# A change to a kernel

A Trainium2 kernel in Tile. Each change is traced through the code before it is run; then its result is given, and at the end why.

## The inputs

From the reference program:

~~~python
D_MODEL = 1024
BATCH = 1
SEQ = 1024
DEPTH = 1
DEC_BATCH = 1
DEC_SEQ = 32
PAST_LEN = 512
CHUNK = 64
RET_HEADS = 4
RET_DK = 128
RET_DV = 128
SB_HEADS = 8
SB_DH = 64
SB_BLOCK = 128
MIX_WIDTH = RET_HEADS * RET_DV + SB_HEADS * SB_DH
N_MEM = 256
MEM_HEADS = 4
MEM_DH = D_MODEL // MEM_HEADS
D_FF = 2816
CONV_W = 3
ROPE_BASE = 10000.0
LN_EPS = 1e-5
RMS_EPS = 1e-6
DN_ALPHA = (2.0 * DEPTH) ** 0.25
DN_BETA = (8.0 * DEPTH) ** -0.25
IN_SIZES = (RET_HEADS * RET_DK, RET_HEADS * RET_DK, RET_HEADS * RET_DV, RET_HEADS * RET_DV,
            SB_HEADS * SB_DH, SB_HEADS * SB_DH, SB_HEADS * SB_DH)
IN_WIDTH = sum(IN_SIZES)
IN_SPLITS = tuple(int(s) for s in np.cumsum(IN_SIZES)[:-1])
kernel_name = "retention_stickbreaking_hybrid_stream_step"
_first_inputs = setup_inputs
_narrow_inputs = setup_inputs
~~~

The reference program's inputs, by name, type and shape:

~~~text
x_prompt: float32 [1, 1024, 1024]
x_sample: float32 [1, 32, 1024]
cache_sb_k: float32 [1, 1, 8, 512, 64]
cache_sb_v: float32 [1, 1, 8, 512, 64]
state_ret: float32 [1, 1, 4, 128, 128]
state_ffn_conv: float32 [1, 1, 2, 5632]
cache_mem_k: float32 [1, 1, 4, 256, 256]
cache_mem_v: float32 [1, 1, 4, 256, 256]
mem_prompt: float32 [1, 256, 1024]
w_in: float32 [1, 1024, 3584]
w_o: float32 [1, 1024, 1024]
ln1_g: float32 [1, 1024]
ln1_b: float32 [1, 1024]
w_q_mem: float32 [1, 1024, 1024]
w_k_mem: float32 [1, 1024, 1024]
w_v_mem: float32 [1, 1024, 1024]
w_o_mem: float32 [1, 1024, 1024]
ln2_g: float32 [1, 1024]
ln2_b: float32 [1, 1024]
w_up: float32 [1, 1024, 5632]
conv_w: float32 [1, 3, 5632]
conv_b: float32 [1, 5632]
w_down: float32 [1, 2816, 1024]
ln3_g: float32 [1, 1024]
ln3_b: float32 [1, 1024]
~~~

## The kernel

This version passes the check below.

~~~python
import math
from contextlib import ExitStack
import numpy as np
import concourse.bass as bass
import concourse.tile as tile
from concourse import mybir
from concourse._compat import with_exitstack
F32 = mybir.dt.float32
F32R = mybir.dt.float32r
AF = mybir.ActivationFunctionType
ALU = mybir.AluOpType
PSUM = bass.MemoryType.PSUM
D = 1024
KT = 8
NP = 1024
NS = 32
NT = NP + NS
NCH = 3
CWS = (384, 384, 288)
CO = (0, 384, 768)
RH = 4
SBH = 8
SDH = 64
PAST = 512
NMEM = 256
MH = 4
MDH = 256
DFF = 2816
NF = DFF // 128
LN_EPS = 1e-5
RMS_EPS = 1e-6
ALPHA = 2.0 ** 0.25
C_COS, C_SIN, C_QD, C_KD, C_MASK, C_INV, C_VAL, C_ID = 0, 576, 1152, 1156, 1160, 1288, 1320, 1352
C_W = 1480
GAMMA = [1.0 - 2.0 ** (-5.0 - h) for h in range(RH)]
def constants():
    pos = np.zeros((128, 9))
    p = np.arange(128)
    for t in range(8):
        pos[:, t] = 128 * t + p
    pos[:, 8] = PAST + p
    inv = (10000.0 ** (-np.arange(64) / 64.0)).astype(np.float32)
    ang = (pos.astype(np.float32)[:, :, None] * inv[None, None, :]).astype(np.float64)
    c = np.zeros((128, C_W), np.float64)
    c[:, C_COS:C_COS + 576] = np.cos(ang).reshape(128, 576)
    c[:, C_SIN:C_SIN + 576] = np.sin(ang).reshape(128, 576)
    for h in range(RH):
        c[:, C_QD + h] = GAMMA[h] ** (p + 1.0)
        c[:, C_KD + h] = GAMMA[h] ** (-(p + 1.0)) * 128.0 ** -0.5
    c[:, C_MASK:C_MASK + 128] = p[None, :] >= p[:, None]
    c[:, C_ID:C_ID + 128] = np.eye(128)
    q = p % 32
    s = np.arange(32)
    c[:, C_INV:C_INV + 32] = s[None, :] >= q[:, None]
    c[:, C_VAL:C_VAL + 32] = s[None, :] < q[:, None]
    return c.astype(np.float32)
@with_exitstack
def trunk(ctx: ExitStack, tc: tile.TileContext, I, O):
    nc = tc.nc
    ET = ctx.enter_context
    dma = nc.sync.dma_start
    dma_out = nc.sync.dma_start
    def pool(name, space=None, side=None):
        kw = {"space": space} if space is not None else {}
        if side:
            kw["side"] = side
        return tc.tile_pool(name=name, bufs=1, reuse_waits="tile", **kw)
    dr = ET(tc.tile_pool(name="dr", bufs=1, space=bass.MemoryType.DRAM))
    qT_s = dr.tile([512, NT], F32, name="qT_s")
    mix_s = dr.tile([8, 128, KT, 128], F32, name="mix_s")
    mixs_s = dr.tile([128, KT, NS], F32, name="mixs_s")
    o_s = dr.tile([8, 128, KT, 128], F32, name="o_s")
    os_s = dr.tile([128, KT, NS], F32, name="os_s")
    x1_s = dr.tile([NT, D], F32, name="x1_s")
    x2_s = dr.tile([NT, D], F32, name="x2_s")
    cpool = ET(tc.tile_pool(name="cpool", bufs=1))
    wp = ET(tc.tile_pool(name="wp", bufs=9))
    rawp = ET(tc.tile_pool(name="rawp", bufs=4))
    xa = ET(tc.tile_pool(name="xa", bufs=1))
    ident = cpool.tile([128, 128], F32, name="ident")
    mhalf = cpool.tile([128, 1], F32, name="mhalf")
    nc.gpsimd.memset(mhalf, -0.5)
    def raw_tile(shape, name):
        return rawp.tile(shape, F32, name=name, tag="raw")
    def split(raw, hi, lo):
        nc.scalar.copy(hi, raw)
        nc.vector.tensor_tensor(out=lo, in0=raw, in1=hi.bitcast(F32), op=ALU.subtract)
    def load_w(src, shape, name):
        raw = raw_tile(shape, "r" + name)
        dma(out=raw, in_=src)
        hi = wp.tile(shape, F32R, name=name + "h", tag="w")
        lo = wp.tile(shape, F32R, name=name + "l", tag="w")
        split(raw, hi, lo)
        return hi, lo
    def rsqrt(out, var, eps):
        nc.gpsimd.tensor_scalar(out=out, in0=var, scalar1=eps, scalar2=None, op0=ALU.add)
        nc.gpsimd.tensor_tensor(out=out, in0=out, in1=mhalf[:out.shape[0]], op=ALU.pow)
    def mm(out, lhsT, rhs, start, stop):
        nc.tensor.matmul(out, lhsT, rhs, start=start, stop=stop)
    def activations(name):
        return [xa.tile([128, KT, 2, w], F32R, name=f"{name}{c}", tag=f"xc{c}") for c, w in enumerate(CWS)]
    def weave(main, side):
        tm, ts = sum(c for c, _ in main), sum(c for c, _ in side)
        side, dm, ds = list(side), 0.0, 0.0
        for c, f in main:
            f()
            dm += c
            while side and ds + 0.5 * side[0][0] <= dm / tm * ts:
                ds += side[0][0]
                side.pop(0)[1]()
        for _, f in side:
            f()
    PARTS = ((0, 3), (3, 6), (6, 8))
    def feat_chunk(acc, wh, wl, X, ks=(0, KT)):
        for k in range(*ks):
            xh, xl = X(k)
            mm(acc, wh[:, k], xh, k == 0, False)
            mm(acc, wh[:, k], xl, False, False)
            mm(acc, wl[:, k], xh, False, k == KT - 1)
    def chunk_of(XC, c):
        return lambda k: (XC[c][:, k, 0], XC[c][:, k, 1])
    def fold_sample(out, acc):
        nc.scalar.copy(out, acc[32:64, :out.shape[1]])
        nc.vector.tensor_tensor(out=out, in0=acc[0:32, :out.shape[1]], in1=out, op=ALU.add)
    ps = ET(tc.tile_pool(name="ps", bufs=2, space=PSUM))
    turns = [0]
    def bank(tag, name, shape=(128, 512)):
        return ps.tile(list(shape), F32, name=name, tag=tag)
    def acc_tile():
        turns[0] += 1
        return bank("pa" if turns[0] % 2 else "pb", "acc")
    RP = ExitStack()
    rp_ = RP.enter_context(pool("rp", side="right"))
    SBP = ExitStack()
    sb = SBP.enter_context(pool("sb"))
    def acc1():
        return bank("pa", "acc1")
    def tr_tile():
        return bank("pc", "tr")
    XC = activations("x")
    def load_x(c, js=range(4)):
        for j in js:
            raw = sb.tile([128, 2, CWS[c]], F32, name=f"rx{c}_{j}", tag="fb"[j % 2], bufs=2)
            dma(out=raw, in_=I[f"xT{c}"][:, 2 * j:2 * j + 2])
            split(raw, XC[c][:, 2 * j:2 * j + 2, 0], XC[c][:, 2 * j:2 * j + 2, 1])
    def qk_chunk(m, w, c):
        st = {}
        def part(p):
            if p == 0:
                st["acc"] = acc1()
            acc = st["acc"]
            feat_chunk(acc[:, :CWS[c]], w[m][0], w[m][1], chunk_of(XC, c), PARTS[p])
            if p == 2:
                ev = rp_.tile([128, 512], F32, name="ev", tag="ev", bufs=2)
                nc.scalar.copy(ev[:, :CWS[c]], acc[:, :CWS[c]])
                dst = qT_s if m < 4 else O["kT"]
                dma_out(out=dst[128 * (m % 4):128 * (m % 4) + 128, CO[c]:CO[c] + CWS[c]], in_=ev[:, :CWS[c]])
        return [(len(range(*PARTS[p])) * 3 * CWS[c] * 0.00042, lambda p=p: part(p)) for p in range(3)]
    first = {}
    raw = raw_tile([128, KT, 128], "rwqk0")
    first[0] = tuple(wp.tile([128, KT, 128], F32R, name="wqk0" + x, tag="w") for x in "hl")
    for j in range(4):
        ks = slice(2 * j, 2 * j + 2)
        dma(out=raw[:, ks], in_=I["wqk"][0, :, ks])
        split(raw[:, ks], first[0][0][:, ks], first[0][1][:, ks])
        load_x(0, (j,))
    first[4] = load_w(I["wqk"][4], [128, KT, 128], "wqk4")
    first[1] = load_w(I["wqk"][1], [128, KT, 128], "wqk1")
    load_x(1)
    first[5] = load_w(I["wqk"][5], [128, KT, 128], "wqk5")
    load_x(2)
    for c in range(NCH):
        for m in (0, 4, 1, 5):
            for _, f in qk_chunk(m, first, c):
                f()
    cst = rp_.tile([128, C_ID], F32, name="cst")
    dma(out=cst, in_=I["consts"][:, 0:C_ID])
    dma(out=ident, in_=I["consts"][:, C_ID:C_ID + 128])
    xs = rp_.tile([128, KT, 64], F32R, name="xs")
    nc.gpsimd.tensor_copy(out=xs.rearrange("p k (a b) -> p k a b", a=2), in_=XC[2][:, :, :, 256:288].bitcast(F32))
    def token_tile(acc, W, t, ks=(0, KT)):
        for k in range(*ks):
            wh, wl = (x[:, k % 2] for x in W[k // 2])
            if t < 8:
                xc, sl = XC[t // 3], slice(128 * (t % 3), 128 * (t % 3) + 128)
                mm(acc, xc[:, k, 0, sl], wh, k == 0, False)
                mm(acc, xc[:, k, 0, sl], wl, False, False)
                mm(acc, xc[:, k, 1, sl], wh, False, k == KT - 1)
            else:
                mm(acc[:64], xs[:, k], wh, k == 0, False)
                mm(acc[:64], xs[:, k], wl, False, k == KT - 1)
    Wv = [load_w(I["wv"][u], [128, 2, 512], f"wv{u}") for u in range(4)]
    for t in range(9):
        acc = acc1()
        token_tile(acc, Wv, t)
        n = 128 if t < 8 else NS
        ev = rp_.tile([128, 512], F32, name="ev", tag="ev", bufs=2)
        if t < 8:
            nc.scalar.copy(ev, acc)
        else:
            fold_sample(ev[:NS], acc)
        dma_out(out=O["v"][128 * t:128 * t + n], in_=ev[:n])
    def retention_weights(h):
        return [load_w(I["wret"][h, u], [128, 2, 512], f"wr{h}_{u}") for u in range(4)]
    RW, RS = {}, {}
    def retention_tile(h, t):
        n = 128 if t < 8 else NS
        st = {}
        def load():
            if t == 8:
                RW[h] = retention_weights(h)
                RS[h, 8] = rp_.tile([128, 128], F32, name="S0", tag="S0", bufs=1)
                dma(out=RS[h, 8], in_=I["state_ret"][h])
        def part(p):
            if p == 0:
                st["acc"] = acc1()
            token_tile(st["acc"], RW[h], t, PARTS[p])
        def post():
            if t < 8:
                src = st["acc"]
            else:
                src = rp_.tile([128, 512], F32, name="ev", tag="ev", bufs=2)
                fold_sample(src[:NS], st["acc"])
            cosb = cst[:n, C_COS + 64 * t:C_COS + 64 * t + 64].unsqueeze(1).broadcast_to([n, 2, 64])
            sinb = cst[:n, C_SIN + 64 * t:C_SIN + 64 * t + 64].unsqueeze(1).broadcast_to([n, 2, 64])
            ra = rp_.tile([128, 2, 2, 64], F32, name="ra", tag="ra", bufs=2)
            rb = rp_.tile([128, 2, 2, 64], F32, name="rb", tag="rb", bufs=1)
            for i, cc in ((0, C_QD), (1, C_KD)):
                v_in = src[:n, 128 * i:128 * i + 128].rearrange("p (a b) -> p a b", a=2)
                sc = cst[:n, cc + h:cc + h + 1]
                nc.vector.scalar_tensor_tensor(out=ra[:n, i], in0=v_in, scalar=sc, in1=cosb,
                                               op0=ALU.mult, op1=ALU.mult)
                nc.vector.scalar_tensor_tensor(out=rb[:n, i], in0=v_in, scalar=sc, in1=sinb,
                                               op0=ALU.mult, op1=ALU.mult)
            sg = rp_.tile([128, 128], F32, name="sg", tag="sg", bufs=2)
            nc.scalar.activation(sg[:n], src[:n, 384:512], AF.Sigmoid)
            vr = rp_.tile([128, 128], F32, name="vr", tag="vr", bufs=2)
            nc.scalar.copy(vr[:n], src[:n, 256:384])
            nc.vector.scalar_tensor_tensor(out=sg[:n], in0=src[:n, 384:512], scalar=math.sqrt(128.0), in1=sg[:n],
                                           op0=ALU.mult, op1=ALU.mult)
            nc.gpsimd.tensor_tensor(out=ra[:n, :, 0], in0=ra[:n, :, 0], in1=rb[:n, :, 1], op=ALU.subtract)
            nc.gpsimd.tensor_tensor(out=ra[:n, :, 1], in0=ra[:n, :, 1], in1=rb[:n, :, 0], op=ALU.add)
            st.update(vr=vr, sg=sg, q=ra[:n, 0].rearrange("p a b -> p (a b)"), k=ra[:n, 1].rearrange("p a b -> p (a b)"))
        def turn():
            tr = tr_tile()
            nc.tensor.transpose(tr[:, 0:n], st["q"], ident[:n, :n])
            nc.tensor.transpose(tr[:, 128:128 + n], st["k"], ident[:n, :n])
            qk = rp_.tile([128, 2, 128], F32, name="qk", tag="qk", bufs=2)
            nc.scalar.copy(qk[:, :, :n], tr[:, 0:256].rearrange("p (a b) -> p a b", a=2)[:, :, :n])
            st.update(qT=qk[:, 0, :n], kT=qk[:, 1, :n])
        def scores():
            rp = bank("pd", "rps")
            mm(rp[:n, 0:n], st["kT"], st["qT"], True, True)
            sm = rp_.tile([128, 128], F32, name="sm", tag="sm", bufs=1)
            nc.vector.tensor_tensor(out=sm[:n, :n], in0=rp[:n, 0:n], in1=cst[:n, C_MASK:C_MASK + n], op=ALU.mult)
            st.update(rp=rp, sm=sm)
        def mix():
            S = RS.get((h, t))
            rp, sm, vr, sg = st["rp"], st["sm"], st["vr"], st["sg"]
            mm(rp[:n, 128:256], sm[:n, :n], vr[:n], True, S is None)
            if S is not None:
                mm(rp[:n, 128:256], st["qT"], S, False, True)
            mm(rp[:, 256:384], st["k"], vr[:n], True, True)
            sq = rp_.tile([128, 128], F32, name="sq", tag="sq", bufs=1)
            ss = rp_.tile([128, 1], F32, name="ss", tag="ss", bufs=2)
            nc.scalar.activation(sq[:n], rp[:n, 128:256], AF.Square, accum_out=ss[:n])
            nc.vector.tensor_tensor(out=sg[:n], in0=rp[:n, 128:256], in1=sg[:n], op=ALU.mult)
            cdec = GAMMA[h] ** n
            S_new = rp_.tile([128, 128], F32, name="S", tag="S", bufs=2)
            if S is None:
                nc.vector.tensor_scalar(out=S_new, in0=rp[:, 256:384], scalar1=cdec, scalar2=None, op0=ALU.mult)
            else:
                nc.gpsimd.tensor_scalar(out=S, in0=S, scalar1=cdec, scalar2=None, op0=ALU.mult)
                nc.vector.scalar_tensor_tensor(out=S_new, in0=rp[:, 256:384], scalar=cdec, in1=S,
                                               op0=ALU.mult, op1=ALU.add)
            RS[h, t + 1] = S_new
            if t >= 7:
                dma_out(out=O["st_p" if t == 7 else "st_s"][h], in_=S_new)
            rsqrt(ss[:n], ss[:n], 128.0 * RMS_EPS)
            nc.scalar.activation(sg[:n], sg[:n], AF.Copy, scale=ss[:n])
        def store():
            tr2 = tr_tile()
            nc.tensor.transpose(tr2[:, 0:n], st["sg"][:n], ident[:n, :n])
            ro = rp_.tile([128, 128], F32, name="ro", tag="ro", bufs=2)
            nc.scalar.copy(ro[:, :n], tr2[:, 0:n])
            dma_out(out=mix_s[t, :, h] if t < 8 else mixs_s[:, h], in_=ro[:, :n])
        return dict(load=load, part=part, post=post, turn=turn, scores=scores, mix=mix, store=store, n=n)
    def retention_steps(tiles):
        T = [retention_tile(h, t) for h, t in tiles]
        N = len(T)
        out = []
        get = lambda i: T[i] if 0 <= i < N else None
        for i in range(N + 2):
            cur, one, two = get(i), get(i - 1), get(i - 2)
            def step(p, cur=cur, one=one, two=two):
                if p == 0:
                    if cur:
                        cur["load"]()
                        cur["part"](0)
                    if two:
                        two["mix"]()
                elif p == 1:
                    if cur:
                        cur["part"](1)
                    if one:
                        one["turn"]()
                    if two:
                        two["store"]()
                else:
                    if cur:
                        cur["part"](2)
                        cur["post"]()
                    if one:
                        one["scores"]()
            for p in range(3):
                out.append((2.0 if cur else 0.4, lambda p=p, step=step: step(p)))
        return out
    def z_tile():
        return bank("pb", "z")
    def pv_tile():
        return bank("pd", "pv")
    def fold_o(pv, e, w):
        ot = sb.tile([128, 256], F32, name="ot", tag="ot", bufs=2)
        sl = slice(64 * e, 64 * e + 64)
        nc.scalar.copy(ot[sl, :w], pv[64:128, :w])
        nc.vector.tensor_tensor(out=ot[sl, :w], in0=pv[0:64, :w], in1=ot[sl, :w], op=ALU.add)
        return ot[sl, :w]
    def dup_load(raw, src):
        dma(out=raw[0:64], in_=src)
        dma(out=raw[64:128], in_=src)
    def stick_head(hd):
        m, e = hd // 2, hd % 2
        rows = slice(64 * hd, 64 * hd + 64)
        H, F, AT = {}, {}, {}
        def prepare():
            qr = raw_tile([128, NP], f"qr{hd}")
            dup_load(qr, qT_s[rows, 0:NP])
            kr = raw_tile([128, NP], f"kr{hd}")
            dup_load(kr, O["kT"][rows, 0:NP])
            vr = raw_tile([128, 8, 64], f"vr{hd}")
            dma(out=vr, in_=O["v"][0:NP, rows].rearrange("(t p) d -> p t d", p=128))
            q = sb.tile([128, NP], F32R, name="sq_", tag="sbq", bufs=2)
            nc.scalar.copy(q, qr)
            nc.vector.tensor_tensor(out=q[64:128], in0=qr[64:128], in1=q[64:128].bitcast(F32), op=ALU.subtract)
            kh = sb.tile([128, 1088], F32R, name="kh", tag="kst", bufs=3)
            kl = sb.tile([128, 1088], F32R, name="kl", tag="kst", bufs=3)
            split(kr, kh[:, :NP], kl[:, :NP])
            v = sb.tile([128, 10, 128], F32R, name="v", tag="sbv", bufs=2)
            split(vr, v[:, 0:8, 0:64], v[:, 0:8, 64:128])
            H.update(q=q, kh=kh, kl=kl, v=v)
        def score(i):
            q, kh, kl = H["q"], H["kh"], H["kl"]
            w = 128 * (i + 1)
            npc = (w + 511) // 512
            pw = max(w // npc, 256)
            f = sb.tile([128, NP], F32, name="f", tag="f", bufs=2)
            b = sb.tile([128, NP], F32, name="b", tag="b", bufs=2)
            for pc in range(npc - 1, -1, -1):
                z = z_tile()
                c0 = pc * pw
                c1 = min(c0 + pw, w)
                mm(z[:, :pw], q[:, 128 * i:128 * i + 128], kh[:, c0:c0 + pw], True, False)
                mm(z[:, :pw], q[:, 128 * i:128 * i + 128], kl[:, c0:c0 + pw], False, True)
                nc.scalar.activation(f[:, c0:c1], z[:, :c1 - c0], AF.Sigmoid, scale=-0.125)
                nc.scalar.activation(b[:, c0:c1], z[:, :c1 - c0], AF.Sigmoid, scale=0.125)
            dg = slice(128 * i, w)
            nc.gpsimd.affine_select(out=f[:, dg], in_=f[:, dg], pattern=[[-1, 128]], compare_op=ALU.is_gt,
                                    fill=1.0, base=0, channel_multiplier=1)
            nc.gpsimd.affine_select(out=b[:, dg], in_=b[:, dg], pattern=[[-1, 128]], compare_op=ALU.is_gt,
                                    fill=0.0, base=0, channel_multiplier=1)
            nc.vector.tensor_tensor_scan(out=f[:, :w][:, ::-1], data0=f[:, :w][:, ::-1], data1=f[:, :w][:, ::-1],
                                         initial=1.0, op0=ALU.mult, op1=ALU.bypass)
            nc.vector.tensor_tensor(out=b[:, :w - 1], in0=b[:, :w - 1], in1=f[:, 1:w], op=ALU.mult)
            F[i] = b
        def turn(i, g):
            half = i % 2
            if half == 0 and g == 0:
                for gg in range((i + 5) // 4):
                    AT[gg] = tuple(sb.tile([128, 4, 256], F32R, name=x, tag="at", bufs=4) for x in ("ath", "atl"))
                jz = i + 1
                for x in AT[jz // 4]:
                    nc.gpsimd.memset(x[:, jz % 4, 0:128].bitcast(F32), 0.0)
            j0, j1 = 4 * g, min(4 * g + 4, i + 1)
            tr = tr_tile()
            for j in range(j0, j1):
                nc.tensor.transpose(tr[:, 128 * (j - j0):128 * (j - j0) + 128], F[i][:, 128 * j:128 * j + 128], ident)
            src = tr[:, :128 * (j1 - j0)].rearrange("p (a b) -> p a b", b=128)
            ah, al = AT[g]
            dsl = slice(128 * half, 128 * half + 128)
            split(src, ah[:, 0:j1 - j0, dsl], al[:, 0:j1 - j0, dsl])
        def value(i):
            pv = pv_tile()
            for j in range(i + 1):
                ah, al = AT[j // 4]
                mm(pv[:, :256], H["v"][:, j], ah[:, j % 4], j == 0, False)
                mm(pv[:, :256], H["v"][:, j], al[:, j % 4], False, j == i)
            o = fold_o(pv, e, 256)
            dma_out(out=mix_s[i - 1:i + 1, 64 * e:64 * e + 64, 4 + m].rearrange("t p c -> p t c"),
                    in_=o.rearrange("p (t c) -> p t c", t=2))
        blocks = []
        for i in range(8):
            tv = [(0.7 * min(4, i + 1 - 4 * g), lambda i=i, g=g: turn(i, g)) for g in range((i + 4) // 4)]
            if i % 2:
                tv.append((0.25 * (i + 1), lambda i=i: value(i)))
            blocks.append(((0.6 * (i + 1), lambda i=i: score(i)), tv))
        return (2.0, prepare), blocks
    NK = PAST + NS
    def stick_sample(m):
        H = {}
        def prepare():
            kr = raw_tile([128, 2, NK], f"ckr{m}")
            for half in range(2):
                hs = slice(64 * half, 64 * half + 64)
                dma(out=kr[hs, :, 0:PAST], in_=I["ck"][m])
                dma(out=kr[hs, :, PAST:NK], in_=O["kT"][128 * m:128 * m + 128, NP:NT].rearrange("(e d) t -> d e t", e=2))
            qr = sb.tile([128, 2, NS], F32, name="qrs", tag="qrs", bufs=1)
            for half in range(2):
                dma(out=qr[64 * half:64 * half + 64], in_=qT_s[128 * m:128 * m + 128, NP:NT].rearrange("(e d) t -> d e t", e=2))
            vr = raw_tile([128, 5, 2, 64], f"cvr{m}")
            dma(out=vr[:, 0:4].rearrange("p t e d -> p t (e d)"), in_=I["cv"][m])
            dma(out=vr[:NS, 4].rearrange("p e d -> p (e d)"), in_=O["v"][NP:NT, 128 * m:128 * m + 128])
            kh = sb.tile([128, 2, NK], F32R, name="kh", tag="kst", bufs=3)
            kl = sb.tile([128, 2, NK], F32R, name="kl", tag="kst", bufs=3)
            split(kr, kh, kl)
            v = sb.tile([128, 5, 2, 128], F32R, name="v", tag="sbv", bufs=2)
            split(vr[:, 0:4], v[:, 0:4, :, 0:64], v[:, 0:4, :, 64:128])
            split(vr[:NS, 4], v[:NS, 4, :, 0:64], v[:NS, 4, :, 64:128])
            q = sb.tile([128, 2, 64], F32R, name="qs", tag="qs", bufs=1)
            nc.gpsimd.memset(q.bitcast(F32), 0.0)
            for e in range(2):
                qe = q[:, e, 32 * e:32 * e + 32]
                nc.scalar.copy(qe, qr[:, e])
                nc.vector.tensor_tensor(out=qe[64:128], in0=qr[64:128, e], in1=qe[64:128].bitcast(F32), op=ALU.subtract)
            H.update(kh=kh, kl=kl, v=v, q=q)
        def score():
            q, kh, kl = H["q"], H["kh"], H["kl"]
            f = sb.tile([128, NP], F32, name="f", tag="f", bufs=2)
            b = sb.tile([128, NP], F32, name="b", tag="b", bufs=2)
            for c0, cw in ((0, PAST), (PAST, NS)):
                z = z_tile()
                for e in range(2):
                    mm(z[:64, :cw], q[:, e], kh[:, e, c0:c0 + cw], e == 0, False)
                    mm(z[:64, :cw], q[:, e], kl[:, e, c0:c0 + cw], False, e == 1)
                nc.scalar.activation(f[:64, c0:c0 + cw], z[:64, :cw], AF.Sigmoid, scale=-0.125)
                nc.scalar.activation(b[:64, c0:c0 + cw], z[:64, :cw], AF.Sigmoid, scale=0.125)
            nc.vector.tensor_tensor(out=f[:64, PAST:NK], in0=f[:64, PAST:NK], in1=cst[:64, C_INV:C_INV + 32], op=ALU.max)
            nc.gpsimd.tensor_tensor(out=b[:64, PAST:NK], in0=b[:64, PAST:NK], in1=cst[:64, C_VAL:C_VAL + 32], op=ALU.mult)
            nc.vector.tensor_tensor_scan(out=f[:64, :NK][:, ::-1], data0=f[:64, :NK][:, ::-1], data1=f[:64, :NK][:, ::-1],
                                         initial=1.0, op0=ALU.mult, op1=ALU.bypass)
            nc.vector.tensor_tensor(out=b[:64, :NK - 1], in0=b[:64, :NK - 1], in1=f[:64, 1:NK], op=ALU.mult)
            H["b"] = b
        def turn():
            b = H["b"]
            tr = tr_tile()
            ah = sb.tile([128, 5, 64], F32R, name="ath", tag="at", bufs=4)
            al = sb.tile([128, 5, 64], F32R, name="atl", tag="at", bufs=4)
            for j in range(5):
                cw = 128 if j < 4 else NS
                nc.tensor.transpose(tr[:cw, 64 * j:64 * j + 64], b[:64, 128 * j:128 * j + cw], ident[:64, :64])
            split(tr[:, 0:256].rearrange("p (a b) -> p a b", b=64), ah[:, 0:4], al[:, 0:4])
            split(tr[:NS, 256:320], ah[:NS, 4], al[:NS, 4])
            H.update(ah=ah, al=al)
        def value():
            v, ah, al = H["v"], H["ah"], H["al"]
            pv = pv_tile()
            for j in range(5):
                n = 128 if j < 4 else NS
                vj = v[:n, j].rearrange("p e d -> p (e d)")
                mm(pv[:64, :256], ah[:n, j], vj, j == 0, False)
                mm(pv[:64, :256], al[:n, j], vj, False, j == 4)
            o = sb.tile([NS, 2, 64], F32, name="os", tag="os", bufs=1)
            for e in range(2):
                rows = slice(32 * e, 32 * e + 32)
                nc.scalar.copy(o[:, e], pv[rows, 128 * e + 64:128 * e + 128])
                nc.vector.tensor_tensor(out=o[:, e], in0=pv[rows, 128 * e:128 * e + 64], in1=o[:, e], op=ALU.add)
            H["o"] = o
        def store():
            tr = tr_tile()
            nc.tensor.transpose(tr[:, :NS], H["o"].rearrange("p e d -> p (e d)"), ident[:NS, :NS])
            ot = sb.tile([128, 256], F32, name="ot", tag="ot", bufs=2)
            nc.scalar.copy(ot[:, :NS], tr[:, :NS])
            dma_out(out=mixs_s[:, 4 + m], in_=ot[:, :NS])
        return (2.0, prepare), [((2.5, score), [(1.5, turn), (1.5, value), (0.3, store)])]
    def stick_steps():
        jobs = []
        for m in range(4):
            jobs += [stick_head(2 * m), stick_head(2 * m + 1), stick_sample(m)]
        out = [jobs[0][0]]
        pending = []
        for n, (_, blocks) in enumerate(jobs):
            for i, (score, rest) in enumerate(blocks):
                out.append(score)
                out += pending
                pending = rest
                if i == max(0, len(blocks) - 4) and n + 1 < len(jobs):
                    out.append(jobs[n + 1][0])
        return out + pending
    QW = {}
    def load_qk(m):
        QW[m] = load_w(I["wqk"][m], [128, KT, 128], f"wqk{m}")
    main = []
    for m in (2, 6, 3, 7):
        main.append((0.01, lambda m=m: load_qk(m)))
        for c in range(NCH):
            main += qk_chunk(m, QW, c)
    ret = retention_steps([(h, t) for h in range(RH) for t in (8, 0, 1, 2, 3, 4, 5, 6, 7)])
    NEND = 3 * 31
    weave(main + ret[:NEND], stick_steps())
    SBP.close()
    a8 = ET(tc.tile_pool(name="a8", bufs=8, reuse_waits="tile"))
    def load_wo(src, name, k, in_w=False):
        if in_w:
            return load_w(src[128 * k:128 * k + 128], [128, D], f"{name}{k}")
        raw = raw_tile([128, D], f"r{name}{k}")
        dma(out=raw, in_=src[128 * k:128 * k + 128])
        w = a8.tile([128, 2, D], F32R, name=f"{name}{k}", tag="a8")
        split(raw, w[:, 0], w[:, 1])
        return w[:, 0], w[:, 1]
    WO = [load_wo(I["wo"], "wo", k) for k in range(KT)]
    for _, f in ret[NEND:]:
        f()
    RP.close()
    def layer_norm(p, r, n, g, b, out, junk=None, halves=1):
        rs = p.tile([128, 1], F32, name="rs", tag="rs", bufs=3)
        if junk is None:
            st = p.tile([128, 2, 6], F32, name="st", tag="st", bufs=3)
            for s in range(2):
                nc.vector.bn_stats(out=st[:n, s], in_=r[:n, 512 * s:512 * s + 512])
            mv = p.tile([128, 2], F32, name="mv", tag="mv", bufs=3)
            nc.vector.bn_aggr(out=mv[:n], in_=st[:n])
            shift, op = mv[:n, 0:1], ALU.subtract
            rsqrt(rs[:n], mv[:n, 1:2], LN_EPS)
        else:
            mv = p.tile([128, 2], F32, name="mv", tag="mv", bufs=3)
            nc.scalar.activation(junk[:n, :D], r[:n], AF.Copy, scale=-1.0 / D, accum_out=mv[:n, 0:1])
            shift, op = mv[:n, 0:1], ALU.add
            nc.scalar.activation(junk[:n, :D], r[:n], AF.Square, bias=shift, accum_out=mv[:n, 1:2])
            nc.gpsimd.tensor_scalar(out=mv[:n, 1:2], in0=mv[:n, 1:2], scalar1=1.0 / D, scalar2=None, op0=ALU.mult)
            rsqrt(rs[:n], mv[:n, 1:2], LN_EPS)
        nc.vector.scalar_tensor_tensor(out=r[:n], in0=r[:n], scalar=shift, in1=g[:n], op0=op, op1=ALU.mult)
        for s in range(halves):
            cs = slice(D // halves * s, D // halves * (s + 1))
            nc.vector.scalar_tensor_tensor(out=out[:n, cs], in0=r[:n, cs], scalar=rs[:n], in1=b[:n, cs],
                                           op0=ALU.mult, op1=ALU.add)
    def load_gb(t, i):
        for j, nm in enumerate(("g", "b")):
            dma(out=t[:, j], in_=I[f"ln{i}_{nm}"].partition_broadcast(128))
        return t[:, 0], t[:, 1]
    def out_proj(p, W, src, src_s, resid, lni, XT, x_out, m_slot):
        g, b = load_gb(p.tile([128, 2, D], F32, name="gb"), lni)
        def transposes(t, n, r):
            off = 128 * (t % 3) if t < 8 else 256
            dst = XT[min(t // 3, 2)]
            for gq in range(2):
                tr = bank("pc", "trx", (128, 4, 128))
                for j in range(4):
                    k = 4 * gq + j
                    nc.tensor.transpose(tr[:, j, :n], r[:n, 128 * k:128 * k + 128], ident[:n, :n])
                ks = slice(4 * gq, 4 * gq + 4)
                split(tr[:, :, :n], dst[:, ks, 0, off:off + n], dst[:, ks, 1, off:off + n])
        pending = None
        for t in (0, 1, 2, 3, 4, 5, 8, 6, 7):
            n = 128 if t < 8 else NS
            rows = slice(128 * t, 128 * t + n)
            mr = raw_tile([128, KT, n], f"mr{lni}_{t}")
            dma(out=mr, in_=src[t] if t < 8 else src_s)
            xr = raw_tile([128, D], f"xr{lni}_{t}")
            dma(out=xr[:n], in_=resid[rows])
            mh, ml, both = m_slot(n)
            split(mr, mh, ml)
            r = p.tile([128, D], F32, name="r", tag="r", bufs=3)
            for s in range(2):
                cs = slice(512 * s, 512 * s + 512)
                acc = acc_tile()
                for k in range(KT):
                    wh, wl = W[k]
                    if t < 8:
                        mm(acc, mh[:, k], wh[:, cs], k == 0, False)
                        mm(acc, mh[:, k], wl[:, cs], False, False)
                        mm(acc, ml[:, k], wh[:, cs], False, k == KT - 1)
                    else:
                        mm(acc[:64], both[:, k], wh[:, cs], k == 0, False)
                        mm(acc[:64], both[:, k], wl[:, cs], False, k == KT - 1)
                if t < 8:
                    nc.vector.scalar_tensor_tensor(out=r[:, cs], in0=xr[:, cs], scalar=ALPHA, in1=acc,
                                                   op0=ALU.mult, op1=ALU.add)
                else:
                    fold_sample(r[:NS, cs], acc)
                    nc.vector.scalar_tensor_tensor(out=r[:NS, cs], in0=xr[:NS, cs], scalar=ALPHA, in1=r[:NS, cs],
                                                   op0=ALU.mult, op1=ALU.add)
            if pending:
                transposes(*pending)
            layer_norm(p, r, n, g, b, r)
            dma_out(out=x_out[rows], in_=r[:n])
            pending = (t, n, r)
        transposes(*pending)
    def w_slots(n):
        if n == 128:
            return tuple(wp.tile([128, KT, 128], F32R, name=x, tag="w") for x in ("mh", "ml")) + (None,)
        both = wp.tile([128, KT, 64], F32R, name="ms", tag="w")
        return both[:, :, 0:32], both[:, :, 32:64], both
    def a8_slots(n):
        if n == 128:
            x = a8.tile([128, 2, KT, 128], F32R, name="mhl", tag="a8")
            return x[:, 0], x[:, 1], None
        both = a8.tile([128, KT, 64], F32R, name="ms", tag="a8")
        return both[:, :, 0:32], both[:, :, 32:64], both
    X1 = activations("x1")
    with pool("p2", side="right") as p2:
        out_proj(p2, WO, mix_s, mixs_s, I["x"], 1, X1, x1_s, w_slots)
    MT = []
    def mem_t(k):
        return MT[k // 4][0][:, k % 4], MT[k // 4][1][:, k % 4]
    def load_mem_t(g):
        raw = raw_tile([128, 4, NMEM], f"rmt{g}")
        dma(out=raw, in_=I["memT"][g])
        x = a8.tile([128, 2, 4, NMEM], F32R, name=f"mta{g}", tag="a8")
        split(raw, x[:, 0], x[:, 1])
        return x[:, 0], x[:, 1]
    P3 = ExitStack()
    p3 = P3.enter_context(pool("p3", side="right"))
    def kv_store(acc, dst_h, dst_l, out):
        ev = p3.tile([128, 256], F32, name="ev3", tag="ev3", bufs=2)
        nc.scalar.copy(ev, acc)
        nc.vector.tensor_copy(out=dst_h, in_=ev)
        nc.vector.tensor_tensor(out=dst_l, in0=ev, in1=dst_h.bitcast(F32), op=ALU.subtract)
        dma_out(out=out, in_=ev)
    def acc3():
        return bank("pa", "acc3")
    def memory_kv(h):
        st = {}
        def keys(d, p):
            if d == 0 and p == 0:
                st["kv"] = KV[h] = a8.tile([128, 2, 4, 256], F32R, name="kv", tag="a8")
            kv = st["kv"]
            m = 2 * h + d
            if p == 0:
                st["w"] = load_w(I["wkm"][m], [128, KT, 128], f"wkm{m}")
                st["acc"] = acc3()
            acc = st["acc"]
            feat_chunk(acc[:, :NMEM], *st["w"], mem_t, (4 * p, 4 * p + 4))
            if p == 1:
                kv_store(acc[:, :NMEM], kv[:, 0, d], kv[:, 1, d], O["mkT"][128 * m:128 * m + 128])
        def values(u, t):
            if u == 0 and t == 0:
                st["accs"] = [acc3(), acc3()]
            accs, kv = st["accs"], st["kv"]
            if t == 0:
                st["w"] = load_w(I["wvm"][h, u], [128, 4, 256], f"wvm{h}_{u}")
            wh, wl = st["w"]
            for j in range(4):
                k = 4 * u + j
                mh, ml = (x[:, 128 * t:128 * t + 128] for x in mem_t(k))
                mm(accs[t][:, :256], mh, wh[:, j], k == 0, False)
                mm(accs[t][:, :256], mh, wl[:, j], False, False)
                mm(accs[t][:, :256], ml, wh[:, j], False, k == KT - 1)
            if u == 1:
                kv_store(accs[t][:, :256], kv[:, 0, 2 + t], kv[:, 1, 2 + t],
                         O["mv"][128 * t:128 * t + 128, MDH * h:MDH * h + MDH])
        return ([(1.3, lambda d=d, p=p: keys(d, p)) for d in range(2) for p in range(2)],
                [(1.3, lambda u=u, t=t: values(u, t)) for u in range(2) for t in range(2)])
    def cached_kv(h):
        raw = raw_tile([128, 4, 256], f"ckv{h}")
        dma(out=raw[:, 0:2], in_=I["cmk"][h])
        dma(out=raw[:, 2:4], in_=I["cmv"][h].rearrange("(t p) d -> p t d", p=128))
        kv = a8.tile([128, 2, 4, 256], F32R, name="kvs", tag="a8")
        split(raw, kv[:, 0], kv[:, 1])
        return kv
    KV, KVS, QM, WQ = {}, {}, {}, {}
    def q_chunk(h, c):
        st = {}
        def half(d, p):
            if p == 0 and c == 0:
                WQ[h, d] = load_w(I["wqm"][2 * h + d], [128, KT, 128], f"wqm{h}_{d}")
            if d == 0 and p == 0:
                QM[h, c] = a8.tile([128, 2, 2, CWS[c]], F32R, name="qm", tag="a8")
            q = QM[h, c]
            if p == 0:
                st["acc"] = acc3()
            acc = st["acc"]
            feat_chunk(acc[:, :CWS[c]], *WQ[h, d], chunk_of(X1, c), PARTS[p])
            if p == 2:
                split(acc[:, :CWS[c]], q[:, d, 0], q[:, d, 1])
        return [(len(range(*PARTS[p])) * 3 * CWS[c] * 0.00042, lambda d=d, p=p: half(d, p))
                for d in range(2) for p in range(3)]
    def memory_steps(h, tiles):
        sample = tiles[0] == 8
        w = NS if sample else 128 * len(tiles)
        T, st = {}, {}
        def scores(ti):
            t = tiles[ti]
            n = 128 if t < 8 else NS
            if ti == 0:
                st["kv"] = KVS[h] if sample else KV[h]
                st["pT"] = p3.tile([128, 2, 2, 384], F32R, name="pT", tag="pT", bufs=2)
            kv = st["kv"]
            c = min(t // 3, 2)
            off = 128 * t - CO[c]
            cs = slice(off, off + n)
            q = QM[h, c]
            sc = bank("pb", "sc", (128, 256))
            for d in range(2):
                mm(sc[:n], q[:, d, 0, cs], kv[:, 0, d], d == 0, False)
                mm(sc[:n], q[:, d, 0, cs], kv[:, 1, d], False, False)
                mm(sc[:n], q[:, d, 1, cs], kv[:, 0, d], False, d == 1)
            mx = p3.tile([128, 1], F32, name="mx", tag="mx", bufs=3)
            nc.vector.reduce_max(out=mx[:n], in_=sc[:n], axis=mybir.AxisListType.X)
            nc.vector.tensor_scalar(out=mx[:n], in0=mx[:n], scalar1=-0.0625, scalar2=None, op0=ALU.mult)
            ex = p3.tile([128, 256], F32, name="ex", tag="ex", bufs=3)
            sm = p3.tile([128, 1], F32, name="sm3", tag="sm3", bufs=3)
            nc.scalar.activation(ex[:n], sc[:n], AF.Exp, scale=0.0625, bias=mx[:n], accum_out=sm[:n])
            nc.vector.reciprocal(out=sm[:n], in_=sm[:n])
            nc.vector.tensor_scalar(out=ex[:n], in0=ex[:n], scalar1=sm[:n], scalar2=None, op0=ALU.mult)
            T[ti] = ex
        def turn(ti):
            n = 128 if tiles[ti] < 8 else NS
            pT = st["pT"]
            tr = bank("pc", "tr3", (128, 2, 128))
            for j in range(2):
                nc.tensor.transpose(tr[:, j, :n], T[ti][:n, 128 * j:128 * j + 128], ident[:n, :n])
            split(tr[:, :, :n], pT[:, 0, :, 128 * ti:128 * ti + n], pT[:, 1, :, 128 * ti:128 * ti + n])
        def values(m):
            kv, pT = st["kv"], st["pT"]
            if sample:
                if m == 0:
                    ov = bank("pd", "ov", (128, 256))
                    for j in range(2):
                        mm(ov[:NS], pT[:, 0, j, :NS], kv[:, 0, 2 + j], j == 0, False)
                        mm(ov[:NS], pT[:, 0, j, :NS], kv[:, 1, 2 + j], False, False)
                        mm(ov[:NS], pT[:, 1, j, :NS], kv[:, 0, 2 + j], False, j == 1)
                    ex = p3.tile([128, 256], F32, name="ex", tag="ex", bufs=3)
                    nc.scalar.copy(ex[:NS], ov[:NS])
                    st["ov"] = ex
                else:
                    tr = bank("pc", "tr3", (128, 2, NS))
                    for j in range(2):
                        nc.tensor.transpose(tr[:, j], st["ov"][:NS, 128 * j:128 * j + 128], ident[:NS, :NS])
                    ot = p3.tile([128, 2, 384], F32, name="ot3", tag="ot3", bufs=1)
                    nc.scalar.copy(ot[:, :, :NS], tr)
                    dma_out(out=os_s[:, 2 * h:2 * h + 2], in_=ot[:, :, :NS])
                return
            if m == 0:
                st["ot"] = p3.tile([128, 2, 384], F32, name="ot3", tag="ot3", bufs=1)
            ot = st["ot"]
            ov = bank("pd", "ov", (128, 384))
            ms = slice(128 * m, 128 * m + 128)
            for j in range(2):
                mm(ov[:, :w], kv[:, 0, 2 + j, ms], pT[:, 0, j, :w], j == 0, False)
                mm(ov[:, :w], kv[:, 0, 2 + j, ms], pT[:, 1, j, :w], False, False)
                mm(ov[:, :w], kv[:, 1, 2 + j, ms], pT[:, 0, j, :w], False, j == 1)
            nc.scalar.copy(ot[:, m, :w], ov[:, :w])
            dma_out(out=o_s[tiles[0]:tiles[-1] + 1, :, 2 * h + m].rearrange("t p c -> p t c"),
                    in_=ot[:, m, :w].rearrange("p (t c) -> p t c", c=128))
        return ([(0.65, lambda i=i: scores(i)) for i in range(len(tiles))],
                [(0.25, lambda i=i: turn(i)) for i in range(len(tiles))],
                [(0.003 * w, lambda m=m: values(m)) for m in range(2)])
    def cache_step(h):
        KVS[h] = cached_kv(h)
    def attention_of(h, c):
        if c < 2:
            sc, tu, va = memory_steps(h, (3 * c, 3 * c + 1, 3 * c + 2))
            return [sc[0], sc[1], tu[0], sc[2], tu[1], tu[2]] + va
        s0, t0, v0 = memory_steps(h, (8,))
        sc, tu, va = memory_steps(h, (6, 7))
        return [(0.1, lambda: cache_step(h)), s0[0], sc[0], t0[0], sc[1], tu[0], v0[0], tu[1], v0[1]] + va
    MKV = [memory_kv(h) for h in range(MH)]
    for _, f in q_chunk(0, 0) + q_chunk(0, 1):
        f()
    MT += [load_mem_t(g) for g in range(2)]
    for _, f in MKV[0][0] + MKV[0][1]:
        f()
    side, WM = attention_of(0, 0) + attention_of(0, 1), []
    for h in range(MH):
        for c in range(NCH):
            if h == 0 and c < 2:
                continue
            main = q_chunk(h, c)
            if h == 0:
                main += MKV[1][0] + MKV[1][1]
            elif c < 2 and h + 1 < MH:
                main += MKV[h + 1][c]
            weave(main, side)
            side = attention_of(h, c)
            if h == MH - 1:
                WM += [load_wo(I["wom"], "wom", k, k > 4) for k in ((0, 1), (2, 3), (4, 5, 6, 7))[c]]
    for _, f in side:
        f()
    P3.close()
    X2 = activations("x2")
    with pool("p3b", side="right") as p3b:
        out_proj(p3b, WM, o_s, os_s, x1_s, 2, X2, x2_s, a8_slots)
    p4 = ET(pool("p4", side="right"))
    UW = NT + 4
    HW = NT + 2
    cw = p4.tile([128, 2 * NF, 4], F32, name="cw")
    dma(out=cw, in_=I["conv"])
    cstate = p4.tile([128, 2 * NF, 2], F32, name="cstate")
    dma(out=cstate, in_=I["cstate"])
    cout = p4.tile([128, 2 * NF, 4], F32, name="cout")
    ACC = [a8.tile([128, 2, D], F32, name=f"accd{i}", tag="a8") for i in range(5)]
    def conv_half(m):
        wh, wl = load_w(I["wup"][m], [128, KT, 128], f"wup{m}")
        u = p4.tile([128, UW], F32, name="u", tag="u", bufs=2)
        nc.gpsimd.memset(u[:, 0:2], 0.0)
        nc.gpsimd.tensor_copy(out=u[:, NP + 2:NP + 4], in_=cstate[:, m])
        for c in range(NCH):
            acc = acc_tile()
            feat_chunk(acc[:, :CWS[c]], wh, wl, chunk_of(X2, c))
            np_ = min(CWS[c], NP - CO[c])
            nc.scalar.copy(u[:, 2 + CO[c]:2 + CO[c] + np_], acc[:, :np_])
            if c == 2:
                nc.scalar.copy(u[:, NP + 4:UW], acc[:, np_:CWS[c]])
        nc.gpsimd.tensor_copy(out=cout[:, m, 0:2], in_=u[:, NP:NP + 2])
        nc.gpsimd.tensor_copy(out=cout[:, m, 2:4], in_=u[:, UW - 2:UW])
        cv = p4.tile([128, HW], F32, name="cv", tag="cv", bufs=2)
        nc.vector.tensor_scalar(out=cv, in0=u[:, 2:UW], scalar1=cw[:, m, 2:3], scalar2=cw[:, m, 3:4],
                                op0=ALU.mult, op1=ALU.add)
        nc.vector.scalar_tensor_tensor(out=cv, in0=u[:, 1:UW - 1], scalar=cw[:, m, 1:2], in1=cv,
                                       op0=ALU.mult, op1=ALU.add)
        nc.vector.scalar_tensor_tensor(out=cv, in0=u[:, 0:UW - 2], scalar=cw[:, m, 0:1], in1=cv,
                                       op0=ALU.mult, op1=ALU.add)
        return cv
    HID, WD = {}, {}
    def gate(i, ca):
        nc.scalar.activation(ca, ca, AF.Silu)
    def hidden(i, ca, cg):
        nc.vector.tensor_tensor(out=ca, in0=ca, in1=cg, op=ALU.mult)
        if i < NF - 1:
            hid = a8.tile([128, 2, NP], F32R, name="hid", tag="a8")
        else:
            hid = xa.tile([128, 2, NP], F32R, name="hid", tag="xc0")
        hs = p4.tile([128, 64], F32R, name="hs", tag="hs", bufs=4)
        split(ca[:, :NP], hid[:, 0], hid[:, 1])
        split(ca[:, NP + 2:HW], hs[:, 0:32], hs[:, 32:64])
        HID[i] = (hid, hs)
    def down(tiles, t, first, banks=("pd", "pc")):
        n = 128 if t < 8 else NS
        if first:
            xr = raw_tile([128, D], f"x2r{t}")
            dma(out=xr[:n], in_=x2_s[128 * t:128 * t + n])
        for s in range(2):
            dn = bank(banks[s], "dn")
            cs = slice(512 * s, 512 * s + 512)
            for i in tiles:
                wh, wl = WD[i]
                hid, hs = HID[i]
                if t < 8:
                    ts_ = slice(128 * t, 128 * t + 128)
                    mm(dn, hid[:, 0, ts_], wh[:, cs], i == tiles[0], False)
                    mm(dn, hid[:, 0, ts_], wl[:, cs], False, False)
                    mm(dn, hid[:, 1, ts_], wh[:, cs], False, i == tiles[-1])
                else:
                    mm(dn[:64], hs, wh[:, cs], i == tiles[0], False)
                    mm(dn[:64], hs, wl[:, cs], False, i == tiles[-1])
            a = ACC[t // 2][:n, t % 2, cs]
            if first:
                nc.vector.scalar_tensor_tensor(out=a, in0=xr[:n, cs], scalar=ALPHA, in1=dn[:n], op0=ALU.mult, op1=ALU.add)
            else:
                nc.vector.tensor_tensor(out=a, in0=dn[:n], in1=a, op=ALU.add)
            if t == 8:
                fs = p4.tile([128, 512], F32, name="fs", tag="fs", bufs=1)
                nc.scalar.copy(fs[:NS], dn[32:64])
                nc.vector.tensor_tensor(out=a, in0=a, in1=fs[:NS], op=ALU.add)
    def load_wd(i):
        WD[i] = load_w(I["wdown"][128 * i:128 * i + 128], [128, D], f"wd{i}")
    pending = None
    for i in range(NF):
        ca = conv_half(i)
        gate(i, ca)
        if pending:
            for t in range(9):
                down(pending, t, pending[0] == 0)
            pending = None
        cg = conv_half(NF + i)
        hidden(i, ca, cg)
        load_wd(i)
        if i % 2 and i < NF - 3:
            pending = (i - 1, i)
    dma_out(out=O["cout"], in_=cout)
    g3, b3 = load_gb(xa.tile([128, 2, D], F32, name="gb3", tag="xc1"), 3)
    for j, t in enumerate((8, 0, 1, 2, 3, 4, 5, 6, 7)):
        n = 128 if t < 8 else NS
        down(tuple(range(NF - 4, NF)), t, False, (("pd", "pc"), ("pa", "pb"))[j % 2])
        a = ACC[t // 2][:, t % 2]
        junk = p4.tile([128, HW], F32, name="junk", tag="cv", bufs=2) if t in (8, 0, 1, 2, 3, 4, 5) else None
        nh = 2 if t == 7 else 1
        layer_norm(p4, a, n, g3, b3, a, junk, nh)
        for s in range(nh):
            cs = slice(D // nh * s, D // nh * (s + 1))
            dma_out(out=O["y"][128 * t:128 * t + n, cs], in_=a[:n, cs])
OUTS = {"y": (NT, D), "kT": (512, NT), "v": (NT, 512), "st_p": (RH, 128, 128), "st_s": (RH, 128, 128),
        "cout": (128, 2 * NF, 4), "mkT": (D, NMEM), "mv": (NMEM, D)}
def lay_out(i):
    a = {k: np.asarray(v) for k, v in i.items()}
    c = np.ascontiguousarray
    x = np.concatenate([a["x_prompt"][0], a["x_sample"][0]], 0)
    w_in = a["w_in"][0]
    def kblocks(w, kk, nb):
        K, N = w.shape
        return c(w.reshape(K // (128 * kk), kk, 128, N // nb, nb).transpose(3, 0, 2, 1, 4))
    def mtiles(w):
        return kblocks(w, 8, 128)[:, 0]
    r = w_in[:, :2048].reshape(D, 4, RH, 128).transpose(0, 2, 1, 3).reshape(D, 2048)
    ck = a["cache_sb_k"][0, 0].reshape(4, 2, PAST, SDH)
    cv = a["cache_sb_v"][0, 0].reshape(4, 2, 4, 128, SDH)
    cmk = a["cache_mem_k"][0, 0]
    conv = np.concatenate([a["conv_w"][0], a["conv_b"]], 0)
    return {
        "consts": constants(),
        "x": x,
        **{f"xT{j}": c(x.T[:, CO[j]:CO[j] + CWS[j]].reshape(KT, 128, CWS[j]).transpose(1, 0, 2)) for j in range(NCH)},
        "wv": kblocks(w_in[:, 3072:], 2, 512)[0],
        "wqk": mtiles(w_in[:, 2048:3072]),
        "wret": kblocks(r, 2, 512),
        "ck": c(ck.transpose(0, 3, 1, 2)),
        "cv": c(cv.transpose(0, 3, 2, 1, 4).reshape(4, 128, 4, 128)),
        "state_ret": c(a["state_ret"][0, 0]),
        "memT": c(a["mem_prompt"][0].T.reshape(2, 4, 128, NMEM).transpose(0, 2, 1, 3)),
        "wkm": mtiles(a["w_k_mem"][0]),
        "wvm": kblocks(a["w_v_mem"][0], 4, 256),
        "wo": c(a["w_o"][0]),
        "wqm": mtiles(a["w_q_mem"][0]),
        "cmk": c(cmk.transpose(0, 2, 1).reshape(MH, 2, 128, NMEM).transpose(0, 2, 1, 3)),
        "cmv": c(a["cache_mem_v"][0, 0]),
        "wom": c(a["w_o_mem"][0]),
        "wup": mtiles(a["w_up"][0]),
        "wdown": c(a["w_down"][0]),
        "conv": c(conv.reshape(4, 2 * NF, 128).transpose(2, 1, 0)),
        "cstate": c(a["state_ffn_conv"][0, 0].reshape(2, 2 * NF, 128).transpose(2, 1, 0)),
        **{f"ln{j}_{s}": c(a[f"ln{j}_{s}"][0]) for j in (1, 2, 3) for s in "gb"},
    }
def gather(r):
    c = np.ascontiguousarray
    kT = r["kT"].reshape(SBH, SDH, NT).transpose(0, 2, 1)
    v = r["v"].reshape(NT, SBH, SDH).transpose(1, 0, 2)
    co = r["cout"].transpose(2, 1, 0).reshape(4, 2 * DFF)
    mk = r["mkT"].reshape(MH, MDH, NMEM).transpose(0, 2, 1)
    mv = r["mv"].reshape(NMEM, MH, MDH).transpose(1, 0, 2)
    out = (r["y"][None, :NP], r["y"][None, NP:], kT[None, None, :, :NP], v[None, None, :, :NP],
           r["st_p"][None, None], co[None, None, :2], mk[None, None], mv[None, None],
           kT[None, None, :, NP:], v[None, None, :, NP:], r["st_s"][None, None], co[None, None, 2:])
    return tuple(c(o) for o in out)
def build(nc, arrays):
    I = {k: nc.dram_tensor("in_" + k, v.shape, F32, kind="ExternalInput").ap() for k, v in arrays.items()}
    O = {k: nc.dram_tensor("out_" + k, s, F32, kind="ExternalOutput").ap() for k, s in OUTS.items()}
    with tile.TileContext(nc) as tc:
        trunk(tc, I, O)
def kernel(**inputs):
    import concourse.bacc as bacc
    from concourse.bass_utils import run_bass_kernel_spmd
    nc = bacc.Bacc("TRN2", target_bir_lowering=False, num_devices=1)
    arrays = lay_out(inputs)
    build(nc, arrays)
    r = run_bass_kernel_spmd(nc, [{"in_" + k: v for k, v in arrays.items()}], core_ids=[0])
    return gather({k: r.results[0]["out_" + k] for k in OUTS})
~~~

## The check

Each version is built for the chip and then run in the instruction-level simulator with its race detector on. The run must end, and the outputs must be finite and agree with the reference within bounds. A version can fail by a data race, a semaphore race, a deadlock, NaN or inf, wrong values, a read of memory that it has not written, or a refusal by the build. The simulator fills memory that was never written with NaN and refuses most reads of bytes that still belong to an earlier tile. Tile gives a tile its slot at its first write; tiles of one tag take their slots in the order in which the code first writes them, while other ready work may be reordered; a deadlock over slots is found when the kernel is built.

## Change 1, to the kernel above

~~~diff
--- before.py
+++ after.py
@@ -486,15 +486,15 @@
         for m in range(4):
             jobs += [stick_head(2 * m), stick_head(2 * m + 1), stick_sample(m)]
         out = [jobs[0][0]]
-        pending = []
+        turns, value, late = [], [], []
         for n, (_, blocks) in enumerate(jobs):
             for i, (score, rest) in enumerate(blocks):
                 out.append(score)
-                out += pending
-                pending = rest
+                out += late + turns
+                late, (turns, value) = value, (rest, []) if i % 2 == 0 or len(blocks) == 1 else (rest[:-1], rest[-1:])
                 if i == max(0, len(blocks) - 4) and n + 1 < len(jobs):
                     out.append(jobs[n + 1][0])
-        return out + pending
+        return out + late + turns + value
     QW = {}
     def load_qk(m):
         QW[m] = load_w(I["wqk"][m], [128, KT, 128], f"wqk{m}")
~~~

### Trace

1. The diff has one hunk, in `stick_steps`.
   - `pending` becomes three lists: `turns, value, late`.
   - After each score, `late + turns` is emitted. An odd head block has its last entry (the `value` closure) moved to `late`, one block later.
   - Even blocks and single-block jobs keep `rest` whole, and the return appends all three lists.
   - No shape, index or pool changes. Only emission order moves, which touches, among others, tags "at", "sbv", "f", "b", "kst", "ot", "raw" and PSUM "pd".

2. The first trips for a head, by hand.
   - Block 0 emits score0, then turns=[t0]. Block 1 emits score1, t0, then turns=[t1], value=[v1].
   - Block 2 emits score2, t1, late=[v1]. Block 3 emits score3, v1, t2. Block 4 emits score4, t3 and then the next `prepare`. Block 5 emits score5, v3, t4.
   - Blocks 6 and 7 emit score6, t5, score7, v5, t6.
   - For odd blocks `rest[-1:]` is indeed `value`, since `if i % 2: tv.append(...)` puts it last.

3. Could `turn(2)` rebind `AT[gg]` before `value(1)` reads it? `late` stands in front of `turns`, so v1 precedes t2, v3 precedes t4 and v5 precedes t6. `AT` is local to each `stick_head`, so the next head's t0 rebinds another dict. The right tiles are read.

4. Slots of "at", four of them. t0 and t2 take one pair each, t4 and t6 two pairs. t4 needs four slots, so t2's pair must be free; its last reader v3 is emitted just before t4. t6 needs v5, also just before. The sample's `turn` takes two after v7. Every need is met by an earlier emission.

5. "f" and "b", two slots each. score(i+2) needs b of block i released by turn(i). The emission is score(i+1), turn(i), score(i+2), as before. Across a sample: score7, t6, score_s, t7, score0'', v7, turn_s, score1''. score0'' follows t7 and score1'' follows turn_s, so both tags rotate.

6. Head to head: block 0 of the next head emits score0', t7; block 1 emits score1', v7, t0'. "sbv" has two slots, and the following `prepare` comes after block 4, so v7 has already released its tile. This boundary is clean.

7. Head to sample to head is tighter. With job n an odd head, the sample's block emits score_s, t7, sets late=[v7], and then `i == max(0, len(blocks) - 4)` emits `prepare` of job n+2. The next score0'' is followed by v7. So `prepare` first writes a third "sbv" tile while the two slots hold head n's `v` and the sample's `v`, and head n's last reader, v7, is emitted later. Formerly v7 came before this `prepare`.

8. Is that a cycle? The blocked instruction is `split(vr, v[:, 0:8, 0:64], ...)`. It waits for v7's matmuls.
   - v7 needs head n's `v` (written), the AT tiles from t7 (emitted before), and a "pd" bank.
   - Earlier "pd" tiles are retention's rps, freed by `mix`; these need "w", "raw" and rp tiles only.
   - The blocked split holds one of four "raw" slots (vr{hd}); qr and kr are released by copies that need "sbq" and "kst".
   - "sbq" takes the slot of head n-1, long finished. "kst" needs slots whose readers are score7 and score_s, both earlier.
   - Three raw slots keep turning for retention weights.
   Nothing v7 needs waits on the new `v`, so v7 is ready work and can be placed ahead of the blocked copy.

9. Could score0'' be stuck between them? It reads q, kh and kl, not `v`, and takes "pb" banks. value1'' is the first reader of the new `v`, after v7. `fold_o` of v7 on ScalarE and VectorE needs "ot" only, and the tile release needs just the matmuls.

10. PSUM: each accumulation in `value` still opens with start at j == 0 in its own "pd" bank. The Trainium skill's PSUM page says `first_mm` clears the bits of the whole bank over the quadrants written; no second group shares that pv tile, so delaying it changes no sum.

11. DRAM order: heads of m=2 need `qT_s` and `kT` from the first about 21 units of main out of about 229. Their `prepare` sits near half of the side total 462, hence near main 110. The earlier shift is at most a few units, so the writes are emitted first.

12. The last job is the sample of m=3: score_s, t7, then the return gives v7, turn, value, store. Nothing is dropped or repeated, and every `mix_s` row is written before `out_proj`.

13. The forecast is a pass. The riskiest access is the new "sbv" write of step 7, which precedes v7 in the code. It closes because `value(7)` reads only `H["v"]` and AT tiles already filled. A deadlock at build remains the main alternative, if slot order held back more than that tag.

Verdict before the run: it passes the check (chance of passing: 70 in 100).

### Result

The version passed the check.

## Why change 1 passed

A near version read memory that it had not written, or went out of bounds:

~~~text
RuntimeError: Attempt to read data for sbuf tensor ath_851 (id: 84) accessed memory that's partially uninitialized
~~~

From that version to this one:

~~~diff
--- before.py
+++ after.py
@@ -487,13 +487,13 @@
             jobs += [stick_head(2 * m), stick_head(2 * m + 1), stick_sample(m)]
         out = [jobs[0][0]]
-        turns, late = [], []
+        turns, value, late = [], [], []
         for n, (_, blocks) in enumerate(jobs):
             for i, (score, rest) in enumerate(blocks):
                 out.append(score)
                 out += late + turns
-                turns, late = (rest, []) if i % 2 == 0 or len(blocks) == 1 else (rest[:-1], rest[-1:])
+                late, (turns, value) = value, (rest, []) if i % 2 == 0 or len(blocks) == 1 else (rest[:-1], rest[-1:])
                 if i == max(0, len(blocks) - 4) and n + 1 < len(jobs):
                     out.append(jobs[n + 1][0])
-        return out + late + turns
+        return out + late + turns + value
     QW = {}
     def load_qk(m):
~~~

The order most easily broken is turn before value. `value(i)` multiplies by whole `ah[:, j % 4]` rows, 256 columns. `turn(i)` with odd `i` fills columns 128 to 255; the even turn fills, or its memset zeroes, only 0 to 127. So `turn(i)` must be emitted first, a rule that follows from the code.

The near version put `rest[-1:]` straight into `late`, and the next block emits `late + turns`. That gives score 2, value 1, turn 1, with the upper half of the "ath" tile unwritten. The message fits: `ath_851` "accessed memory that's partially uninitialized"; the likely reader is `value(1)`, as the message names no instruction.

The passing line `late, (turns, value) = value, ...` holds the value for one more block: score 2, turn 1, score 3, value 1, turn 2. The value still precedes `turn(2)`, which rebinds `AT`. In the original kernel `pending = rest` kept turns and value in one list, in order.

The other risk is the "sbv" tile written by the `prepare` that follows a sample score, now emitted before `value(7)` of the head whose slot it reuses. `value(7)` depends on nothing from that `prepare`, so it can be scheduled first; the build found no deadlock.

On a chip. No chip run of this version is shown, and a pass in the simulator leaves that open.

The trace in hindsight. Step 2 decided it: its sequence "score2, t1" then "score3, v1, t2" puts each turn ahead of its value, the order the near version breaks. Step 3 closed the rebinding of `AT`, and step 8 the late `value(7)`. The recount agrees: 42.6 + 186 = 228.6 for main, 461.6 for the side list. Step 8's list of what `value(7)` waits for is too short: "pd" also holds the `pv` tiles of earlier values, freed by `fold_o`, and the retention chain also takes "pa" and "pc" banks. None of these waits on the new `v`, so its conclusion stands. The trace never asked outright whether value 1 could meet an unfilled half; step 13 says only "AT tiles already filled". Step 8 rested on the scheduler moving ready work past a blocked copy. The pass settles step 13's doubt about a deadlock at build.

To carry over. When a consumer is split off its producers' list to be issued later, write out the emitted sequence and check that it falls after the last producer of its tile and before the step that rebinds that tile.
